# A change to a kernel

A Trainium2 kernel in raw Bass. Each change is traced through the code before it is run; then its result is given, and at the end why.

## The inputs

From the reference program:

~~~python
D_MODEL = 1024
BATCH = 1
SEQ = 256
DEPTH = 1
SC_WIDTH = D_MODEL // 4
SC_GROUPS = 4
SC_KERNEL = 3
SB_HEAD_DIM = 64
SB_HEADS = (D_MODEL // 4) // SB_HEAD_DIM
SB_WIDTH = SB_HEADS * SB_HEAD_DIM
SB_BLOCK = 128
SSM_INNER = D_MODEL // 2
SSM_HEAD_DIM = 64
SSM_HEADS = SSM_INNER // SSM_HEAD_DIM
SSM_GROUPS = 2
SSM_STATE = 64
SSM_CONV = 4
SSM_CHUNK = 256
SSM_CONV_DIM = SSM_INNER + 2 * SSM_GROUPS * SSM_STATE
N_BRANCH = 3
FFN_HIDDEN = -(-8 * D_MODEL // (3 * 256)) * 256
NORM_EPS = 1e-6
N_MOD = 6
PROJ_SIZES = (SC_WIDTH, SC_WIDTH, SC_WIDTH,
              SB_WIDTH, SB_WIDTH, SB_WIDTH,
              SSM_INNER, SSM_CONV_DIM, SSM_HEADS,
              D_MODEL, D_MODEL, D_MODEL)
IN_PROJ = sum(PROJ_SIZES)
MIX_WIDTH = D_MODEL
ATTN_WIDTH = MIX_WIDTH // 2
POOL_WIDTH = MIX_WIDTH - ATTN_WIDTH
N_HEADS = 8
HEAD_DIM = ATTN_WIDTH // N_HEADS
DILATED_BRANCHES = ((128, 1), (512, 4), (2048, 16))
MAX_SPAN = 2048
Q_BLOCK = 128
POOL_WINDOWS = (2, 4, 8, 16)
def setup_inputs(seed=0):
    out = dict(first_inputs(seed))
    for name, value in second_inputs(seed + 1).items():
        if name != "x":
            out[name + "_2"] = value
    return out
def setup_inputs(seed=0):
    import zlib
    import numpy as np
    out = dict(_drawn_inputs(seed))
    spreads = {}
    factors = {'ssm_conv_b': 8.0,
     'ssm_d': 6.394,
     'ssm_norm_w': 4.662,
     'b_ada_2': 5.412,
     'norm1_g_2': 5.341,
     'pool_scale_2': 3.599,
     'norm2_g_2': 3.697}
    for name, (base, spread) in spreads.items():
        noise = np.random.default_rng([zlib.crc32(name.encode()), seed]).standard_normal(out[name].shape)
        drawn = base * np.exp(spread * noise) if base else spread * noise
        out[name] = __import__('jax').numpy.asarray(drawn.astype(out[name].dtype))
    for name, factor in factors.items():
        out[name] = (out[name] * factor).astype(out[name].dtype)
    return out
~~~

## The kernel

This version passes the check below. Parts that the changes do not touch are left out, as marked.

~~~python
from collections import deque
from contextlib import ExitStack
import numpy as np
import concourse.bass as bass
from concourse import mybir
ALU = mybir.AluOpType
ACT = mybir.ActivationFunctionType
F32 = mybir.dt.float32
F32R = mybir.dt.float32r
U32 = mybir.dt.uint32
X = mybir.AxisListType.X
P = 128
D = 1024
T = 256
NT = T // P
KC = D // P
# ... lines 17 to 31 left out
ORDER = [("xbc", j) for j in range(3)] + [("sc", j) for j in range(3)] + [("qk", 0), ("qk", 1), ("v", 0)]
ORDER += [("z", 0), ("z", 1)] + [("gl", j) for j in range(12)]
ORDER += [("br", j) for j in range(4)] + [("wo", j) for j in range(4)]
# ... lines 35 to 65 left out
for _name, _n in (("c", 8), ("c2", 8), ("mod_b", 96), ("g_pre_mix", 8), ("g_pre_ffn", 8), ("g_post_mix", 8),
                  ("g_post_ffn", 8), ("norm1", 8), ("norm2", 8), ("ssm_b", 6), ("ssm_w", 24), ("sc_w", 6),
                  ("ssm_norm", 4), ("pool_scale", 4), ("ssm_d", 4), ("dt_b", 8), ("a_log", 8),
                  ("ident", P), ("tri", P), ("ones", P), ("suffix", P), ("w_dt", 64),
# ... lines 70 to 75 left out
def build(nc, stream, mod_w, small, x, band, final_g, experts, out):
    with ExitStack() as ctx:
# ... lines 78 to 105 left out
        mT_flat = sb("mT", KC * T)
        mT = mT_flat[:, :].rearrange("p (k t) -> p k t", k=KC)
# ... lines 108 to 116 left out
        ps = ctx.enter_context(nc.psum_tensor("ps", [P, 8, 512], F32))
        BM, BX = 2, 7
# ... lines 119 to 125 left out
        def c_(name, a=0, b=None):
            lo, hi = SMALL[name]
            return sm[:, lo + a:(hi if b is None else lo + b)]
# ... lines 129 to 141 left out
        def early_bank(j):
            return (BM, BX, BM, BM)[j]
# ... lines 144 to 152 left out
        xbc = cut(areaA, 1554, 6, T)
# ... lines 154 to 163 left out
        x_tok = cut(areaB, 8192, NT, 512)
# ... lines 165 to 173 left out
        hT_h, hT_l = rounded("hT_h", "mT", 0, KC, T), rounded("hT_l", "hT", 0, KC, T)
# ... lines 175 to 212 left out
        dve_step, act_step = sem("dve_step"), sem("act_step")
# ... lines 214 to 220 left out
        diag_ready, row_mm, row_ready = sem("diag_ready"), sem("row_mm"), sem("row_ready")
        dt_mm, dt_lin, dt_exp, dt_one, dt_log, a_exp, a_ready = (
            sem("dt_mm"), sem("dt_lin"), sem("dt_exp"), sem("dt_one"), sem("dt_log"), sem("a_exp"), sem("a_ready"))
        conv_done, xbc_ready = sem("conv_done"), sem("xbc_ready")
# ... lines 225 to 227 left out
        acs_mm, dec_arg, dec_exp, xs_T, x_tok_ready, bc_mm, w_ready, y_mm = (
            sem("acs_mm"), sem("dec_arg"), sem("dec_exp"), sem("xs_T"), sem("x_tok_ready"), sem("bc_mm"),
# ... lines 230 to 232 left out
        merged = sem("merged")
# ... lines 234 to 325 left out
        def _(pe):
            mm = nc.tensor.matmul
            def arrived(kind, j):
                u = AT[kind, j]
                if kind == "wq":
                    pe.wait_ge(query_in[j], 16)
                    return query_w[j]
                if (kind, j) == ("wo2", 2):
                    pe.wait_ge(wo2_in, 16)
                    return spare[:, :]
                pe.wait_ge(w_in[u % RING], 16 * (u // RING + 1))
                return slot[u % RING]
# ... lines 338 to 348 left out
            def mod_units(*ms):
                for m in ms:
                    pe.wait_ge(mod_summed, m + 1)
                    if m in MOD_READS:
                        pe.wait_ge(mod_read, MOD_EARLY // 2 + MOD_READS.index(m))
                    elif m in (4, 6):
                        pe.wait_ge(mod_read, (1, 3)[m // 2 - 2])
                    mod_sum_over_partitions(m)
# ... lines 357 to 389 left out
            def proj_T(kind, j):
                w = arrived(kind, j)
                gemm_T(w, bank_free(), hT).then_inc(unit_done, 1)
            def transposes(n):
                for t in range(NT):
                    pe.wait_ge(xn_ready, NT * n + t + 1)
                    for k in range(KC):
                        last = nc.tensor.transpose(ps[:, B3 + k // 2, (k % 2) * T + t * P:(k % 2) * T + (t + 1) * P],
                                                   xn[:, t, k * P:(k + 1) * P], c_("ident"))
# ... lines 399 to 407 left out
            def broadcast_half(n, h):
                pe.wait_ge(diag_ready, n + 1)
                if 2 * n + h > 0:
                    pe.wait_ge(row_ready, 2 * n + h)
                mm(ps[:, BX, :], c_("ones"), (diag2 if n == 4 else diag)[:, 512 * h:512 * h + 512], start=True, stop=True)\
                    .then_inc(row_mm, 1)
            def broadcast_row(n):
                for h in range(2):
                    broadcast_half(n, h)
            def wide(kind, j, lhs):
                w = arrived(kind, j)
                bank = B3 + 2 * (j // 2)
                for t in range(NT):
                    for k in range(4):
                        kk = 4 * (j % 2) + k
                        last = mm(ps[:, bank + t, :], lhs[:, kk, t * P:(t + 1) * P], w[:, 512 * k:512 * k + 512],
                                  start=(kk == 0), stop=(kk == KC - 1))
                last.then_inc(unit_done, 1)
            pe.wait_ge(small_in, 16)
            mod_units(0, 1)
            transposes(0)
            def xbc_part(j, *ks):
                w = arrived("xbc", j)
                for b in range(2):
                    for k in ks:
                        pe.wait_ge(hT_act, k + 1)
                        at = (b * KC + k) * P
                        last = mm(ps[:, (0, 1, BX)[j], b * T:(b + 1) * T], w[:, at:at + P], hT[:, k, :],
                                  start=(k == 0 and b == 0), stop=(k == KC - 1), skip_group_check=True)
                if KC - 1 in ks:
                    last.then_inc(unit_done, 1)
            xbc_part(0, 0, 1)
            mod_units(2, 3)
            xbc_part(0, 2, 3)
            mod_units(4, 5)
            xbc_part(1, 0, 1, 2, 3)
            xbc_part(0, 4, 5)
            xbc_part(1, 4, 5)
            mod_units(6, 7)
            pe.wait_ge(mod_read, 2)
            xbc_part(2, 0, 1)
            xbc_part(0, 6, 7)
            xbc_part(1, 6, 7)
            xbc_part(2, 2, 3, 4, 5, 6, 7)
            evacs[0] = 3
            proj_T("sc", 0)
            pe.wait_ge(evac, 3)
            for t in range(NT):
                for k in range(KC):
                    last = mm(ps[:, BX, 8 * t:8 * t + 8], hT[:, k, t * P:(t + 1) * P],
                              c_("w_dt", 8 * k, 8 * k + 8), start=(k == 0), stop=(k == KC - 1))
            last.then_inc(dt_mm, 1)
            for j in range(1, 3):
                proj_T("sc", j)
            for j in range(2):
                proj_T("qk", j)
            w = arrived("v", 0)
            bank = bank_free()
            for t in range(NT):
                for k in range(KC):
                    last = mm(ps[:, bank, t * T:(t + 1) * T], hT[:, k, t * P:(t + 1) * P], w[:, k * T:(k + 1) * T],
                              start=(k == 0), stop=(k == KC - 1))
            last.then_inc(unit_done, 1)
            def sb_scores(h, part, stop):
                r = slice(64 * (h % 2), 64 * (h % 2) + 64)
                q, k = qk[r, h // 2, :], qk[r, 2 + h // 2, :]
                if part == 0:
                    return mm(ps[:, B3 + h, 0:T], k[:, 0:P], q[:, :], start=True, stop=stop)
                return mm(ps[:, B3 + h, T:T + P], k[:, P:T], q[:, P:T], start=True, stop=stop)
            pe.wait_ge(evac, 8)
            for h in range(4):
                sb_scores(h, 0, True)
                last = sb_scores(h, 1, True)
            last.then_inc(sb_z, 1)
            for j in range(2):
# ... lines 483 to 490 stand in the diff
                        sb_scores(h, 0, False)
                        mm(ps[:, B3 + h, P:T], c_("ones"), sbl[:, h, T:T + P], start=False, stop=False)
                        mm(ps[:, B3 + h, 0:T], c_("suffix"), sbl[:, h, 0:T], start=False, stop=True)
# ... lines 494 to 508 stand in the diff
                    acs = ps[:, BX, 0:16]
                    mm(acs[:, 0:8], c_("tri"), dtb[:, 16:24], start=True, stop=True)
                    mm(acs[:, 8:16], c_("ones"), dtb[:, 16:24], start=True, stop=False)
                    mm(acs[:, 8:16], c_("tri"), dtb[:, 24:32], start=False, stop=True).then_inc(acs_col_mm, 1)
                if j == 6:
                    pe.wait_ge(acs_read, 1)
                    pe.wait_ge(sb_att, 1)
                    pe.wait_ge(evac, 9)
                    for h in range(4):
                        r = slice(64 * (h % 2), 64 * (h % 2) + 64)
                        o = ps[r, BX, (h // 2) * T:(h // 2) * T + T]
                        mm(o, v1[:, 0, 64 * h:64 * h + 64], sba[:, h, 0:T], start=True, stop=True)
                        last = mm(o[:, P:T], v1[:, 1, 64 * h:64 * h + 64], sba[:, h, T:T + P], start=False, stop=True,
                                  skip_group_check=True)
                    last.then_inc(sb_out, 1)
                    pe.wait_ge(a_ready, 2)
                    lo = SMALL["tri"][0]
                    for h in range(8):
                        o = ps[:, B3 + h // 2, (h % 2) * T:(h % 2) * T + T]
                        mm(o, a_rep[:, h, :], sm[:, lo:lo + T], start=True, stop=True)
# ... lines 529 to 535 stand in the diff
                        r = slice(64 * g, 64 * g + 64)
                        mm(ps[:, B3 + g, 0:T], xbc[r, 4, 0:P], xbc[r, 5, :], start=True, stop=True)
                        last = mm(ps[:, B3 + g, T:T + P], xbc[r, 4, P:T], xbc[r, 5, P:T], start=True, stop=True)
                    last.then_inc(bc_mm, 1)
                if j == 8:
                    pe.wait_ge(w_ready, 16)
                    for h in range(8):
                        r = slice(64 * (h % 2), 64 * (h % 2) + 64)
                        b = h // 2
                        o = ps[r, B3 + 2 + b // 2, (b % 2) * T:(b % 2) * T + T]
                        mm(o, x_tok[:, 0, 64 * h:64 * h + 64], decay[:, h, 0:T], start=True, stop=True)
                        last = mm(o[:, P:T], x_tok[:, 1, 64 * h:64 * h + 64], decay[:, h, T:T + P], start=False, stop=True,
                                  skip_group_check=True)
                    last.then_inc(y_mm, 1)
                if j == 9:
                    pe.wait_ge(ysq_ready, 1)
                    pe.wait_ge(sb_y, 1)
                    for g in range(2):
                        for b in range(2):
# ... lines 555 to 561 stand in the diff
                if j == 1:
                    pe.wait_ge(yms, 1)
                    pe.wait_ge(evac, 23)
                if j >= 2:
                    pe.wait_ge(merged, j - 1)
                w = arrived("br", j)
                banks = (3, 4, 5) if j % 2 == 0 else (6, 7, 0)
                at = 0
                for n, (y, kc) in enumerate(((ya, 2), (yb, 2), (yc, 4))):
                    for b in range(2):
                        for k in range(kc):
                            last = mm(ps[:, banks[n], b * T:(b + 1) * T], w[:, at:at + P], y[:, k, :],
# ... lines 574 to 590 stand in the diff
                    last.then_inc(y_tile, 1)
            def tile_transposes(n, t):
                pe.wait_ge(xn_ready, NT * n + t + 1)
                for k in range(KC):
                    last = nc.tensor.transpose(ps[:, B3 + t + 2 * (k // 4), (k % 4) * P:(k % 4 + 1) * P],
                                               xn[:, t, k * P:(k + 1) * P], c_("ident"))
                    if t == 1 and k % 4 == 3:
                        last.then_inc(x_T, 2)
            tile_transposes(1, 0)
            mod_units(*range(20, 24))
            tile_transposes(1, 1)
            def gate_up(j, bank):
                gemm3_T(parts("gu", j), bank).then_inc(unit_done, 1)
            def down(w, first, final):
                for a in range(2):
                    for b in range(2):
                        f, t = (b, a) if final else (a, b)
                        for n in range(2):
                            cols_f = slice(f * D + 512 * n, f * D + 512 * n + 512)
                            last = mm3(ps[:, B3 + 2 * n + t, :],
                                       [v[:, f, t * P:(t + 1) * P] for v in (hid_h, hid_l)],
                                       [v[:, cols_f] for v in w], first and f == 0, final and f == 1,
                                       skip_group_check=True)
                    if final and a == 0:
                        last.then_inc(y_tile, 1)
                last.then_inc(unit_done, 1)
            def first_two(kind, new):
                both = (parts(kind, 0), parts(kind, 1))
                for k in (0, 4, 1, 5, 2, 6, 3, 7):
                    hT_chunk(new, k)
                    for j, w in enumerate(both):
                        for b in range(2):
                            at = (b * KC + k) * P
                            last = mm3(ps[:, j, b * T:(b + 1) * T], [v[:, at:at + P] for v in w],
                                       [v[:, k, :] for v in hT_parts], k == 0 and b == 0, k == KC - 1,
                                       skip_group_check=True)
                        if k == KC - 1:
                            last.then_inc(unit_done, 1)
            first_two("gu", 1)
            pe.wait_ge(hid_ready, 1)
            gate_up(2, 0)
            mod_units(*range(24, MOD_FRONT))
            pe.wait_ge(hid_ready, 2)
            down(parts("dn", 0), True, False)
            gate_up(3, 1)
            with pe.Fori(2, PAIRS) as i:
                def parts_of(n):
                    u0 = AT["gu", 4] + n
                    pe.wait_ge(lo_dve, 3 * i + (u0 - SPLIT0 + 1 - 6))
                    pe.wait_ge(lo_pool, 3 * i + (u0 - SPLIT0 + 1 - 6))
                    return w_hi[u0 % RING], w_lo[u0 % RING]
                w = parts_of(0)
                pe.wait_ge(hid_ready, 2 * i - 1)
                gemm3_T(w, 0).then_inc(unit_done, 1)
                for n in range(2):
                    pe.wait_ge(mod_summed, 2 * i + (25 + n))
                    mod_sum_over_partitions(n, [ps[:, BM, bass.ds(4 * i + (48 + 2 * n + b), 1)] for b in range(2)])
                w = parts_of(1)
                pe.wait_ge(hid_ready, 2 * i)
                down(w, False, False)
                gemm3_T(parts_of(2), 1).then_inc(unit_done, 1)
            broadcast_half(1, 0)
            mod_units(46, 47)
            broadcast_half(1, 1)
            pe.wait_ge(hid_ready, FB)
            down(parts("dn", PAIRS - 1), False, True)
            tile_transposes(2, 0)
            tile_transposes(2, 1)
            evacs[0] = 24
            first_two("qk2", 2)
            for j in range(2, 4):
                w = parts("qk2", j)
                pe.wait_ge(evac, 23 + j - 1)
                gemm3_T(w, j % 2).then_inc(unit_done, 1)
            def token_part(kind, j, t, bank):
                w = parts(kind, j)
                for k in range(4):
                    kk = 4 * j + k
                    last = mm3(ps[:, bank, :], [v[:, kk, t * P:(t + 1) * P] for v in hT_parts],
                               [v[:, 512 * k:512 * k + 512] for v in w], kk == 0, kk == KC - 1)
# ... lines 671 to 683 left out
            def att_transposes(b):
# ... lines 685 to 690 left out
                for n in range(4):
                    for m in range(3):
                        at = 2048 * (1 - b) + 384 * n + P * m
                        last = nc.tensor.transpose(flat[:, at:at + P], pnrm[b][:, n, P * m:P * m + P], c_("ident"))
                last.then_inc(at_T, 1)
            def att_values(b):
# ... lines 697 to 701 left out
                for n in range(4):
                    h = 4 * b + n
                    r = slice(64 * (h % 2), 64 * (h % 2) + 64)
                    o = ps[r, BX, (n // 2) * T:(n // 2) * T + T]
# ... lines 706 to 715 left out
            broadcast_half(2, 0)
            att_scores(1)
            broadcast_half(2, 1)
# ... lines 719 to 729 left out
            token_part("v2", 0, 1, BX).then_inc(unit_done, 1)
# ... lines 731 to 737 left out
            token_part("v2", 1, 1, BX).then_inc(unit_done, 1)
            def wo2_part(j, t, ks=range(4)):
                w = arrived("wo2", j)
                lhs = pool_T if j % 2 else mT
# ... lines 742 to 761 left out
            def transposes_of(t):
                pe.wait_ge(xn_ready, NT * 3 + t + 1)
                for k in range(KC):
                    last = nc.tensor.transpose(ps[:, B3 + t + 2 * (k // 4), (k % 4) * P:(k % 4 + 1) * P],
                                               xn[:, t, k * P:(k + 1) * P], c_("ident"))
                    if k % 4 == 3:
                        last.then_inc(x_T, 2)
            def first_query(t):
                w = arrived("wq", 0)
# ... lines 771 to 789 left out
            broadcast_half(3, 0)
            wo2_part(2, 1).then_inc(unit_done, 1)
            broadcast_half(3, 1)
            broadcast_half(4, 0)
            broadcast_half(4, 1)
# ... lines 795 to 799 left out
            def sub_scores(h):
# ... lines 801 to 805 left out
                for t in range(NT):
                    for p in range(2):
                        last = mm(ps[:, (BM, BX)[h % 2], (2 * t + p) * P:(2 * t + p + 1) * P],
# ... lines 809 to 811 left out
            def head_query(h):
                w = arrived("wq", h)
# ... lines 814 to 829 left out
            for h in range(1, HEADS):
# ... lines 831 to 834 left out
                if h == 3:
                    pe.wait_ge(s_ready, 2)
                    broadcast_half(5, 0)
                    expert_sums(n, n + 3)
                    broadcast_half(5, 1)
# ... lines 840 to 846 left out
        def _(act):
# ... lines 848 to 870 left out
            def square_root(n, w):
                act.wait_ge(mean_sq, n + 1)
                A(stat[:, 32 + 2 * (n % 8):32 + 2 * (n % 8) + w], stat[:, 48 + 2 * (n % 8):48 + 2 * (n % 8) + w],
                  ACT.Sqrt).then_inc(root, 1)
            def hT_part(n):
                for k in range(KC if n == 0 else 4):
                    act.wait_ge(x_T, KC // 2 * n + (k // 2 + 1 if n == 0 else 2 * (k // 4) + 2))
                    src = transposed(n, k)
                    act.wait_ge(col_ready, 2 * (k // 2) + 2 if n == 0 else (8, 10, 11, 15)[n])
                    scale, bias = (cols[:, c + k:c + k + 1] for c in (16 * n, 16 * n + 8))
                    A(by_tile(hT[:, k, :]), src, ACT.Identity, scale=scale, bias=bias).then_inc(hT_act, 1)
                    if n in (1, 2):
                        A(by_tile(hT_h[:, k, :]), src, ACT.Identity, scale=scale, bias=bias).then_inc(hTh_act, 1)
            def hT_tile(t):
                act.wait_ge(col_ready, 15)
                for k in range(KC):
                    act.wait_ge(x_T, KC // 2 * (3 + t) + 2 * (k // 4) + 2)
                    A(hT[:, k, t * P:(t + 1) * P], ps[:, B3 + t + 2 * (k // 4), (k % 4) * P:(k % 4 + 1) * P],
                      ACT.Identity, scale=cols[:, 48 + k:49 + k], bias=cols[:, 56 + k:57 + k]).then_inc(hT_act, 1)
            def copy_out(kind, j, dst, func=ACT.Identity, scale=1.0, bank=0, w=512):
                act.wait_ge(unit_done, DONE(kind, j))
                src = ps[:, bank, :].rearrange("p (b t) -> p b t", b=2)
                A(dst, src, func, scale=scale).then_inc(evac, 1)
            def split_hi(u, i=0):
                act.wait_ge(w_in[u % RING], i * 16 + 16 * (u // RING + 1))
                if u >= SPLIT0 + RING:
                    act.wait_ge(unit_done, i * RING + (u - RING + 1))
                A(w_hi[u % RING], slot[u % RING], ACT.Identity).then_inc(hi_ready, 1)
            def half_copy(n, h, half):
                act.wait_ge(row_mm, 2 * n + h + 1)
                A(half, ps[:, BX, :], ACT.Identity).then_inc(row_ready, 1)
            def row_copy(n, halves):
                for h in range(2):
                    half_copy(n, h, halves[h])
            gate_halves = [gate_row[:, 0:512], gate_row[:, 512:1024]]
            act.wait_ge(c_in, 16)
            A(cols[:, 48:64], c_("c", 0, 16), ACT.Silu).then_inc(c_silu, 1)
            act.wait_ge(x_in, 16)
            squares(0, [x_sb[:, t, :] for t in range(NT)], [xn[:, t, :] for t in range(NT)])
            square_root(0, 2)
            act.wait_ge(small_in, 16)
            A(dtb[:, 32:40], c_("a_log"), ACT.Exp).then_inc(a_exp, 1)
            hT_part(0)
            n = 0
            for j in range(3):
                copy_out("xbc", j, xbc_raw[:, 2 * j:2 * j + 2, 3:], bank=(0, 1, BX)[j])
                n += 1
            for j in range(3):
                copy_out("sc", j, sc[:, 2 * j:2 * j + 2, :], bank=n % 2)
                n += 1
            act.wait_ge(dt_lin, 2)
            A(dtb[:, 64:80], dtb[:, 48:64], ACT.Exp, scale=-1.0).then_inc(dt_exp, 1)
            act.wait_ge(dt_one, 1)
            A(dtb[:, 96:112], dtb[:, 80:96], ACT.Ln).then_inc(dt_log, 1)
            for j in range(2):
                copy_out("qk", j, qk[:, 2 * j:2 * j + 2, :], scale=(0.125 if j == 0 else 1.0), bank=n % 2)
                n += 1
            copy_out("v", 0, v1, bank=n % 2)
            n += 1
            z4 = ps[:, B3:B3 + 4, 0:384]
            act.wait_ge(sb_z, 1)
            step(A(sbl, z4, ACT.Abs))
            step.wait()
            step(A(sbl, sbl, ACT.Exp, scale=-1.0))
            step.wait()
            A(sbl, sbl, ACT.Ln, bias=1.0).then_inc(sb_log, 1)
            for b in range(6):
                act.wait_ge(conv_done, b + 1)
                A(xbc[:, b, :], xbc[:, b, :], ACT.Silu, bias=c_("ssm_b", b, b + 1)).then_inc(xbc_ready, 1)
            for j in range(2):
                copy_out("z", j, zg[:, 2 * j:2 * j + 2, :], func=ACT.Silu, bank=n % 2)
                n += 1
# ... lines 943 to 954 stand in the diff
                if j == 6:
                    for hh in range(2):
                        act.wait_ge(dec_arg, 8 * hh + 8)
                        A(decay[:, 4 * hh:4 * hh + 4, :], decay[:, 4 * hh:4 * hh + 4, :], ACT.Exp)\
                            .then_inc(dec_exp, 1)
                if j == 9:
                    act.wait_ge(yms, 1)
                    A(ysq[:, 0:2, :], ysq[:, 0:2, :], ACT.Sqrt).then_inc(yroot, 1)
            row_copy(0, gate_halves)
            act.wait_ge(merged, 4)
            split_hi(SPLIT0)
            A(stat[:, 46:47], c_("ones", 0, 1), ACT.Sqrt)
            act.wait_ge(unit_done, DONE("wo", 1))
            y_square(1, 0, 0)
            y_square(1, 1, 0)
            act.wait_ge(y_tile, 1)
            y_square(1, 0, 1)
            y_square_root(1, 0)
            x_squares(1, 0)
            x_square_root(1, 0)
            act.wait_ge(unit_done, DONE("wo", 3))
            y_square(1, 1, 1)
            y_square_root(1, 1)
            x_squares(1, 1)
            x_square_root(1, 1)
            split_hi(SPLIT0 + 1)
            hT_part(1)
            split_hi(SPLIT0 + 2)
            for f in range(2):
                act.wait_ge(unit_done, DONE("gu", f))
                A(sg[:, f, :], ps[:, f, 0:T], ACT.Silu).then_inc(silu_done, 1)
                split_hi(SPLIT0 + 3 + f)
            with act.Fori(1, PAIRS) as i:
                for f in range(2):
                    act.wait_ge(unit_done, 3 * i + (AT["gu", 2 + f] - 3 + 1))
                    act.wait_ge(hid_ready, 2 * i + (f - 1))
                    A(sg[:, f, :], ps[:, f, 0:T], ACT.Silu).then_inc(silu_done, 1)
                    if f == 0:
                        split_hi(SPLIT0 + 5 - 3, i)
                        split_hi(SPLIT0 + 6 - 3, i)
                    else:
                        split_hi(SPLIT0 + 7 - 3, i)
            act.wait_ge(gated, 4)
            row_copy(1, gate_halves)
            A(stat[:, 46:47], c_("ones", 0, 1), ACT.Sqrt)
            act.wait_ge(y_tile, 2)
            for b in range(2):
                y_square(2, 0, b)
            y_square_root(2, 0)
            act.wait_ge(unit_done, DONE("dn", PAIRS - 1))
            for b in range(2):
                y_square(2, 1, b)
            y_square_root(2, 1)
            x_squares(2, 0)
            x_squares(2, 1)
            x_square_root(2, 0)
            x_square_root(2, 1)
            split_hi(AT["qk2", 2])
            hT_part(2)
            for j in range(4):
                copy_out("qk2", j, qk2[:, 2 * j:2 * j + 2, :], bank=j % 2)
                split_hi(AT["qk2", 3] + j)
            split_hi(AT["v2", 1])
            def token_major(kind, dst, banks):
                act.wait_ge(unit_done, DONE(kind, 1))
                for t in range(NT):
                    A(dst[:, t, :], ps[:, banks[t], :], ACT.Identity).then_inc(evac, 1)
            def att_exp(b):
                act.wait_ge(at_max, b + 1)
                for n in range(4):
                    for t, (lo, hi) in enumerate(((0, P), (P, 384))):
                        A(pnrm[b][:, n, lo:hi], pexp[:, n, lo:hi], ACT.Exp, scale=0.125,
                          bias=stat[:, 4 * t + n:4 * t + n + 1]).then_inc(at_exp, 1)
            def pT_copy(b):
# ... lines 1029 to 1032 left out
                A(pT, flat_ps[:, at:at + 1536].rearrange("p (a b) -> p a b", a=4), ACT.Identity).then_inc(at_pT, 1)
            def o_copy(b):
                act.wait_ge(at_pv, b + 1)
                A(mT[:, 2 * b:2 * b + 2, :], ps[:, BX, :].rearrange("p (b t) -> p b t", b=2), ACT.Identity)\
# ... lines 1037 to 1044 left out
            A(pooled, flat_ps[:, 0:1024].rearrange("p (a b) -> p a b", a=4), ACT.Identity).then_inc(pool_ev, 1)
            pT_copy(0)
            act.wait_ge(pool_out, 1)
            for g in range(4):
                A(pool_T[:, g, :], flat_ps[:, g * T:(g + 1) * T], ACT.Identity,
                  scale=c_("pool_scale", g, g + 1)).then_inc(act_step if g < 3 else pool_y, 1)
            step.n += 3
            token_major("v2", v2, (BM, BX))
# ... lines 1053 to 1064 left out
            A(cut(qh[:, 0, :], 0, 2, T)[:, :, 0:P], cut(ps[:, 0, :], 0, 2, T)[:, :, 0:P], ACT.Identity)\
                .then_inc(q_first, 1)
            act.wait_ge(s_first_mm, 1)
            A(score[0][:, 0:T], ps[:, BM, 0:T], ACT.Identity).then_inc(s_first, 1)
            row_copy(3, scale_row)
            row_copy(4, shift_row)
            def score_copy(h):
# ... lines 1072 to 1074 left out
                A(score[h], ps[:, (BM, BX)[h % 2], :], ACT.Identity).then_inc(s_ready, 1)
            def head_copy(h):
# ... lines 1077 to 1079 left out
                A(qh[:, h % 2, :], ps[:, h % 2, :], ACT.Identity).then_inc(evac, 1)
# ... lines 1081 to 1084 left out
            def weigh(n):
# ... lines 1086 to 1092 left out
                step(A(weight, weight, ACT.Identity, scale=gate_h[h % 2][:, t, n % TOPK:n % TOPK + 1]))
# ... lines 1094 to 1096 left out
                A(spread_w[n // FEW % 2][:, n % FEW, :], c_("ident"), ACT.Identity, scale=weight)\
# ... lines 1098 to 1103 left out
            A(cut(qh[:, 0, :], 0, 2, T)[:, :, P:T], cut(ps[:, 0, :], 0, 2, T)[:, :, P:T], ACT.Identity).then_inc(evac, 1)
            act.wait_ge(s_mm, 1)
            A(score[0][:, T:2 * T], ps[:, BM, T:2 * T], ACT.Identity).then_inc(s_ready, 1)
# ... lines 1107 to 1136 left out
            A(xn[:, 1, 512:], y_tmp[:, 0:512], ACT.Identity, scale=stat[:, 45:46]).then_inc(last_out, 1)
# ... lines 1138 to 1208 left out
        def _(dve):
# ... lines 1210 to 1302 left out
            def mod_units(m0, m1, between=None):
                for m in range(m0, m1, 2):
                    if m == 0:
                        dve.wait_ge(c_silu, 1)
                    elif m >= 4:
                        dve.wait_ge(mod_used, m - 2 if m < MOD_EARLY else max(MOD_EARLY, m - 6))
                    for n in range(2):
                        dve.wait_ge(*mod_arrived(m + n))
                    vec = cols[:, 48 + 8 * (m // 24):56 + 8 * (m // 24)]
                    for at, ins in enumerate(mod_products([mod_place(m), mod_place(m + 1)], sum_place(m), vec,
                                                          step.wait)):
                        step(ins)
                        if at == 3 and between:
                            between()
# ... lines 1317 to 1327 left out
            def modulation(m0, m1):
# ... lines 1329 to 1331 left out
                dve.wait_ge(mod_read, MOD_EARLY // 2 + MOD_READS.index(m1))
            ident8 = c_("ident").unsqueeze(1).to_broadcast([P, 8, P])
# ... lines 1334 to 1343 left out
            mod_units(0, 2)
            normalise_input()
            mod_units(2, 4, lambda: early_columns(0))
            mod_units(4, 6, lambda: early_columns(1))
            early_columns(2)
            mod_units(6, 8)
            early_columns(3)
            for k in range(4):
                for b in range(6):
                    w = c_("ssm_w", 4 * b + k, 4 * b + k + 1)
                    if k == 0:
                        if b % 2 == 0:
                            dve.wait_ge(evac, b // 2 + 1)
                        step(V.tensor_scalar(xbc[:, b, :], xbc_raw[:, b, 0:T], w, None, ALU.mult))
                    else:
                        step.wait(5)
                        ins = V.scalar_tensor_tensor(out=xbc[:, b, :], in0=xbc_raw[:, b, k:k + T], scalar=w,
                                                     in1=xbc[:, b, :], op0=ALU.mult, op1=ALU.add)
                        if k < 3:
                            step(ins)
                        else:
                            ins.then_inc(conv_done, 1)
                if k == 2:
                    step.wait()
            dt, a, ea = dtb[:, 0:16], dtb[:, 16:32], dtb[:, 32:40]
            mag, e, u, l, lin = dtb[:, 48:64], dtb[:, 64:80], dtb[:, 80:96], dtb[:, 96:112], dtb[:, 112:128]
            dve.wait_ge(dt_mm, 1)
            step(V.tensor_tensor(lin.rearrange("p (t h) -> p t h", t=NT),
                                 ps[:, BX, 0:16].rearrange("p (t h) -> p t h", t=NT),
                                 c_("dt_b").unsqueeze(1).to_broadcast([P, NT, 8]), ALU.add))
            step.wait()
            V.scalar_tensor_tensor(out=mag, in0=lin, scalar=-1.0, in1=lin, op0=ALU.mult, op1=ALU.max)\
                .then_inc(dt_lin, 1)
            V.tensor_scalar(lin, lin, 0.0, None, ALU.max).then_inc(dt_lin, 1)
            mod_units(8, 10)
            dve.wait_ge(dt_exp, 1)
            V.tensor_scalar(u, e, 1.0, None, ALU.add).then_inc(dt_one, 1)
            dve.wait_ge(dt_one, 1)
            step(V.scalar_tensor_tensor(out=dtb[:, 128:144], in0=u, scalar=-1.0, in1=e, op0=ALU.add,
                                        op1=ALU.subtract))
            step(V.reciprocal(dtb[:, 144:160], u))
            step.wait()
            step(V.scalar_tensor_tensor(out=dtb[:, 160:176], in0=dtb[:, 128:144], scalar=-1.0, in1=dtb[:, 144:160],
                                        op0=ALU.mult, op1=ALU.mult))
            dve.wait_ge(dt_log, 1)
            dve.wait_ge(dt_lin, 2)
            step(V.tensor_tensor(lin, lin, l, ALU.add))
            step.wait()
            step(V.tensor_tensor(dt, lin, dtb[:, 160:176], ALU.add))
            step.wait()
            dve.wait_ge(a_exp, 1)
            V.scalar_tensor_tensor(out=a.rearrange("p (t h) -> p t h", t=NT),
                                   in0=dt.rearrange("p (t h) -> p t h", t=NT), scalar=-1.0,
                                   in1=ea.unsqueeze(1).to_broadcast([P, NT, 8]), op0=ALU.mult, op1=ALU.mult)\
                .then_inc(a_ready, 1)
            dve.wait_ge(a_ready, 1)
            V.tensor_copy(a_rep, a.unsqueeze(2).to_broadcast([P, 16, P])).then_inc(a_ready, 1)
            dve.wait_ge(evac, 6)
            step(V.tensor_tensor(cx[:, :, 2:], sc[:, 2:4, :], sc[:, 4:6, :], ALU.mult))
            step.wait()
            for k in range(3):
                for b in range(2):
                    w = c_("sc_w", 3 * b + k, 3 * b + k + 1)
                    if k == 0:
                        step(V.tensor_scalar(ya[:, b, :], cx[:, b, 0:T], w, None, ALU.mult))
                    else:
                        step.wait(1)
                        step(V.scalar_tensor_tensor(out=ya[:, b, :], in0=cx[:, b, k:k + T], scalar=w,
                                                    in1=ya[:, b, :], op0=ALU.mult, op1=ALU.add))
            step.wait()
            V.tensor_tensor(ya, ya, sc[:, 0:2, :], ALU.mult).then_inc(ya_ready, 1)
            mod_units(10, 12)
            z4 = ps[:, B3:B3 + 4, 0:384]
            dve.wait_ge(sb_log, 1)
            for h in range(4):
                step(V.scalar_tensor_tensor(out=sbl[:, h, :], in0=ps[:, B3 + h, 0:384], scalar=0.0,
                                            in1=sbl[:, h, :], op0=ALU.max, op1=ALU.add))
            step.wait()
# ... lines 1422 to 1432 stand in the diff
            dve.wait_ge(acs_mm, 1)
            dve.wait_ge(acs_read, 1)
            for h in range(8):
                col = ps[:, B3 + h // 2, (h % 2) * T:(h % 2) * T + T]
                V.scalar_tensor_tensor(out=decay[:, h, 0:T], in0=col, scalar=dtb[:, 176 + h:177 + h],
                                       in1=c_("ssm_bias", 0, T), op0=ALU.subtract, op1=ALU.add).then_inc(dec_arg, 1)
                V.scalar_tensor_tensor(out=decay[:, h, T:384], in0=col[:, P:T], scalar=dtb[:, 184 + h:185 + h],
                                       in1=c_("ssm_bias", T, 384), op0=ALU.subtract, op1=ALU.add)\
                    .then_inc(dec_arg, 1)
            dve.wait_ge(bc_mm, 1)
            for h in range(8):
                if h % 4 == 0:
                    dve.wait_ge(dec_exp, h // 4 + 1)
                for t, (lo, hi) in enumerate(((0, T), (T, 384))):
                    V.scalar_tensor_tensor(out=decay[:, h, lo:hi], in0=decay[:, h, lo:hi],
                                           scalar=dt[:, 8 * t + h:8 * t + h + 1], in1=ps[:, B3 + h // 4, lo:hi],
                                           op0=ALU.mult, op1=ALU.mult).then_inc(w_ready, 1)
            mod_units(22, 24)
            dve.wait_ge(y_mm, 1)
            for b in range(4):
                step(V.scalar_tensor_tensor(out=yc[:, b, :], in0=xbc[:, b, :], scalar=c_("ssm_d", b, b + 1),
                                            in1=ps[:, B3 + 2 + b // 2, (b % 2) * T:(b % 2) * T + T],
                                            op0=ALU.mult, op1=ALU.add))
            step.wait()
            step(V.tensor_tensor(yc, yc, zg, ALU.mult))
            step.wait()
            V.tensor_tensor(ysq, yc, yc, ALU.mult).then_inc(ysq_ready, 1)
            dve.wait_ge(ysum_mm, 1)
            V.tensor_scalar(ysq[:, 0:2, :], ps[:, BX, :].rearrange("p (b t) -> p b t", b=2), 1.0 / (2 * P), EPS, ALU.mult,
                            ALU.add).then_inc(yms, 1)
            dve.wait_ge(yroot, 1)
            step(V.reciprocal(ysq[:, 0:2, :], ysq[:, 0:2, :]))
            step.wait()
            for b in range(4):
                ins = V.scalar_tensor_tensor(out=yc[:, b, :], in0=yc[:, b, :], scalar=c_("ssm_norm", b, b + 1),
                                             in1=ysq[:, b // 2, :], op0=ALU.mult, op1=ALU.mult)
                if b < 3:
                    step(ins)
            step.wait()
            ins.then_inc(yc_ready, 1)
            modulation(8, 20)
            step(V.tensor_tensor(modT[:, 16:24], modT[:, 16:24], c_("g_post_mix"), ALU.mult))
            step.wait()
            spread(0, modT[:, 16:24])
            step(V.scalar_tensor_tensor(out=cols[:, 16:24], in0=modT[:, 32:40], scalar=1.0, in1=c_("g_pre_ffn"),
                                        op0=ALU.add, op1=ALU.mult))
            V.tensor_copy(cols[:, 24:32], modT[:, 24:32]).then_inc(col_ready, 2)
            mod_units(24, 26)
            for j in range(4):
                dve.wait_ge(unit_done, DONE("br", j))
                if j == 0:
                    dve.wait_ge(evac, 23)
                banks = (3, 4, 5) if j % 2 == 0 else (6, 7, 0)
                pr = prod[3 * (j % 2):3 * (j % 2) + 3]
                for n in range(3):
                    step(V.tensor_tensor(pr[n], ps[:, banks[n], :].rearrange("p (b t) -> p b t", b=2),
                                         gates[:, 8 * n + 2 * j:8 * n + 2 * j + 2, :], ALU.mult))
                step.wait()
                step(V.tensor_tensor(pr[0], pr[0], pr[1], ALU.add))
                step.wait()
                V.tensor_tensor(mT[:, 2 * j:2 * j + 2, :], pr[0], pr[2], ALU.add).then_inc(merged, 1)
            mod_units(26, MOD_FRONT)
            split_lo(SPLIT0)
            dve.wait_ge(row_ready, 2)
            gate_y(1, 0, 0)
            gate_y(1, 1, 0)
            residual_and_norm(1)
            split_lo(SPLIT0 + 1)
            hT_part(1)
            def hidden(f, i=0):
                dve.wait_ge(silu_done, i * 2 + (f + 1))
                up = ps[:, f, T:2 * T]
# ... lines 1505 to 1782 left out
            for n in range(8, EXPERTS_EACH):
# ... lines 1784 to 1808 left out
                if h < HEADS - 1:
                    at = (14, 17, 20, 23) if h == 0 else (3, 7, 11, 15)
                    if k in at[0::2]:
                        route_keys(h + 1, at.index(k) // 2)
                    if k in at[1::2]:
                        route_pairs(h + 1, at.index(k) // 2)
# ... lines 1815 to 1843 left out
def _constants():
    p, c = np.arange(P)[:, None], np.arange(P)[None, :]
    key, wide = np.arange(P)[:, None], np.arange(T)[None, :]
    strict = np.concatenate([key < wide, key < np.arange(P)[None, :]], 1)
    loose = np.concatenate([key <= wide, key <= np.arange(P)[None, :]], 1)
    dist = np.concatenate([p - c, P + p - wide], 1)
# ... lines 1850 to 1858 left out
    return {
        "ident": p == c, "tri": p <= c, "ones": np.ones((P, P)), "suffix": p >= c,
# ... lines 1861 to 1864 left out
def kernel(**inputs):
# ... lines 1866 to 1876 left out
    part = {n: w_in[:, at[i]:at[i + 1]] for i, n in enumerate(("sc", "q", "k", "v", "z", "xbc", "dt", "gl"))}
# ... lines 1878 to 1880 left out
    kinds = {
        "xbc": _t_units(part["xbc"]), "sc": _t_units(part["sc"]),
# ... lines 1883 to 1886 left out
        "wo": _m_units(f["w_o"]), "gu": gu,
# ... lines 1888 to 1927 left out
~~~

## The check

Each version is built for the chip and then run in the instruction-level simulator with its race detector on. The run must end, and the outputs must be finite and agree with the reference within bounds. A version can fail by a data race, a semaphore race, a deadlock, NaN or inf, wrong values, a read of memory that it has not written, or a refusal by the build. The simulator fills memory that was never written with NaN and refuses most reads of bytes that still belong to an earlier tile.

## Change 1, to the kernel above

~~~diff
--- before.py
+++ after.py
@@ -483,8 +483,8 @@
                 proj_T("z", j)
             for j in range(12):
                 proj_T("gl", j)
-                if j == 3:
-                    mod_units(*range(8, 12))
+                if j in (0, 3, 10):
+                    mod_units(*range(8 + 4 * (0, 3, 10).index(j), 12 + 4 * (0, 3, 10).index(j)))
                 if j == 2:
                     pe.wait_ge(sb_lk, 1)
                     for h in range(4):
@@ -494,15 +494,15 @@
                         sb_scores(h, 1, False)
                         last = mm(ps[:, B3 + h, T:T + P], c_("suffix"), sbl[:, h, T:T + P], start=False, stop=True)
                     last.then_inc(sb_sum, 1)
-                if j == 4:
-                    for t in range(NT):
-                        pe.wait_ge(xbc_ready, 6)
-                        if t:
-                            pe.wait_ge(x_tok_ready, t)
-                        for b in range(4):
-                            last = nc.tensor.transpose(ps[:, BX, b * P:(b + 1) * P], xbc[:, b, t * P:(t + 1) * P],
-                                                       c_("ident"))
-                        last.then_inc(xs_T, 1)
+                if j in (3, 4):
+                    t = j - 3
+                    pe.wait_ge(xbc_ready, 6)
+                    if t:
+                        pe.wait_ge(x_tok_ready, t)
+                    for b in range(4):
+                        last = nc.tensor.transpose(ps[:, BX, b * P:(b + 1) * P], xbc[:, b, t * P:(t + 1) * P],
+                                                   c_("ident"))
+                    last.then_inc(xs_T, 1)
                 if j == 5:
                     pe.wait_ge(a_ready, 1)
                     pe.wait_ge(x_tok_ready, NT)
@@ -529,7 +529,6 @@
                         last = mm(o[:, P:T], a_rep[:, 8 + h, :], c_("tri"), start=False, stop=True,
                                   skip_group_check=True)
                     last.then_inc(acs_mm, 1)
-                    mod_units(*range(12, 16))
                 if j == 7:
                     pe.wait_ge(dec_arg, 16)
                     for g in range(2):
@@ -555,7 +554,6 @@
                             last = mm(ps[:, BX, g * T:(g + 1) * T], c_("ones"), ysq[:, 2 * g + b, :], start=(b == 0),
                                       stop=(b == 1))
                     last.then_inc(ysum_mm, 1)
-            mod_units(*range(16, 20))
             pe.wait_ge(ya_ready, 1)
             pe.wait_ge(yc_ready, 1)
             for j in range(4):
@@ -574,17 +572,17 @@
                                       start=(k == 0), stop=(k == kc - 1))
                             at += P
                 last.then_inc(unit_done, 1)
-            pe.wait_ge(merged, 4)
             for j in range(2):
+                pe.wait_ge(merged, 3 + j)
                 wide("wo", j, mT)
                 broadcast_half(0, j)
-            wo_rest = [arrived("wo", j) for j in (2, 3)]
             for t in range(NT):
                 for j in range(2):
+                    w = arrived("wo", 2 + j)
                     for k in range(4):
                         kk = 4 * j + k
                         last = mm(ps[:, B3 + 2 + t, :], mT[:, kk, t * P:(t + 1) * P],
-                                  wo_rest[j][:, 512 * k:512 * k + 512], start=(kk == 0), stop=(kk == KC - 1))
+                                  w[:, 512 * k:512 * k + 512], start=(kk == 0), stop=(kk == KC - 1))
                     if t == 1:
                         last.then_inc(unit_done, 1)
                 if t == 0:
@@ -943,12 +941,12 @@
             for j in range(12):
                 copy_out("gl", j, gates[:, 2 * j:2 * j + 2, :], func=ACT.Sigmoid, bank=n % 2)
                 n += 1
+                if j in (3, 4):
+                    act.wait_ge(xs_T, j - 2)
+                    A(x_tok[:, j - 3, :], ps[:, BX, :], ACT.Identity).then_inc(x_tok_ready, 1)
                 if j == 4:
                     act.wait_ge(sb_arg, 1)
                     A(sba, sba, ACT.Exp).then_inc(sb_att, 1)
-                    for t in range(NT):
-                        act.wait_ge(xs_T, t + 1)
-                        A(x_tok[:, t, :], ps[:, BX, :], ACT.Identity).then_inc(x_tok_ready, 1)
                 if j == 6:
                     act.wait_ge(sb_out, 1)
                     A(yb, ps[:, BX, :].rearrange("p (b t) -> p b t", b=2), ACT.Identity).then_inc(sb_y, 1)
@@ -1422,11 +1420,11 @@
             dve.wait_ge(late_in, 16)
             V.tensor_tensor(sbl, sbl, c_("sb_keep").unsqueeze(1).to_broadcast([P, 4, 384]), ALU.mult)\
                 .then_inc(sb_lk, 1)
-            mod_units(12, 16)
+            mod_units(12, 18)
             dve.wait_ge(sb_sum, 1)
             V.tensor_tensor(sba, z4, c_("sb_bias").unsqueeze(1).to_broadcast([P, 4, 384]), ALU.add)\
                 .then_inc(sb_arg, 1)
-            mod_units(16, 20)
+            mod_units(18, 20)
             dve.wait_ge(acs_col_mm, 1)
             V.tensor_copy(dtb[:, 176:192], ps[:, BX, 0:16]).then_inc(acs_read, 1)
             mod_units(20, 22)
~~~

### Trace

1. Hunks in order.
   - PE `gl` loop: `mod_units` 8–11, 12–15 and 16–19 now run at j = 0, 3 and 10 (previously j = 3, j = 6 and after the loop). Touches bank BM = 2, `mod_summed`, `mod_used`.
   - PE transposes of `xbc` into BX = 7: t = 0 at j = 3, t = 1 at j = 4. Semaphores `xs_T`, `x_tok_ready`.
   - The j = 6 call and the post-loop call of `mod_units` are removed.
   - PE `wo`: `pe.wait_ge(merged, 4)` becomes `pe.wait_ge(merged, 3 + j)` inside the loop. `arrived("wo", 2 + j)` moves into the t, j loop. Banks B3.., BX.
   - ACT: the `x_tok` copies are split over j = 3 and 4, ahead of the `sb_arg` wait.
   - DVE: `mod_units(12, 16)`/`(16, 20)` become `(12, 18)`/`(18, 20)`.

2. Does PE at j = 0 wait on DVE work that needs a later PE step? It needs `mod_summed` >= 12, so DVE must finish `mod_units(8, 10)` and `(10, 12)`. Before these DVE waits on `dt_mm`, `dt_exp`, `dt_log`, `a_exp` and `evac` 6. All come from PE or ACT work issued before `gl` 0. ACT's `dt_log` needs `dt_one`, which follows `mod_units(8, 10)` with no PE step between. No cycle shows here. The DMA issue order for the mod slices is left out.

3. PE at j = 3 needs `mod_summed` >= 16, from DVE m = 12 and 14. MOD_EARLY is left out. The printed uses (four early column groups, `MOD_EARLY // 2` reads) fit 8, so those trips wait on `mod_used` >= 8. DVE reaches them after `sb_log` and `late_in`, neither of which needs PE past the `sb_z` scores. The trip m = 16 waits on `mod_used` >= 10, which PE supplies at j = 0. This closes as well.

4. DVE now runs m = 16 before `sb_sum`. PE signals `sb_sum` at j = 2, before the j = 3 mod units, so DVE is not held by it. m = 18 needs `mod_used` 12 (j = 0), m = 20 needs 14 and m = 22 needs 16 (j = 3), m = 24 needs 18 and m = 26 needs 20 (j = 10). PE at j = 10 needs `mod_summed` 20, and DVE produces that before its `acs_col_mm` wait. Each supply comes ahead of its demand.

5. Is BX free at j = 3? Its previous content is the dt product, read by DVE into `lin`. `xbc_ready` >= 6 comes from ACT, which earlier waited `act.wait_ge(dt_lin, 2)`, and `dt_lin` follows a `step.wait()` on that read. The j = 2 sums write B3..B3+3, not BX. Closed by the `xbc_ready` wait.

6. The t = 1 transposes wait on `x_tok_ready` >= 1, signalled by ACT after `gl` 3 is copied and BX is read. ACT then waits `xs_T` >= 2, which PE gives at j = 4 with no need of `sb_arg`. At j = 5, `pe.wait_ge(x_tok_ready, NT)` guards BX before `acs`. The order is complete.

7. Could the earlier write of `x_tok` (areaB at 8192) land on something alive? The area map is left out. What the old position gained was `sb_arg`, which implies that the `sb_sum` reads finished. `xs_T` comes from a PE instruction after those matmuls, and matmuls complete in program order per the Trainium skill's TensorE page. PE also passed `mod_summed` 16, so DVE was past the `cx`, `sc` and `sb_lk` lines. No exposed reader appears on the printed lines.

8. Now `wo`. Does `wide("wo", 0, mT)` under `merged` >= 3 read finished data? It uses kk = 0..3, that is `mT` chunks written by DVE j = 0 and 1, covered by `merged` 2. `wide("wo", 1, ...)` reads kk = 4..7 and waits on `merged` >= 4. The operand side is sound.

9. Output banks of `wide` for j = 0, 1: `bank = B3 + 2 * (j // 2)`, banks 3 and 4 (B3's definition is left out; four banks lie between BM = 2 and BX = 7). Branch unit j = 2 used `(3, 4, 5)`, whose DVE reads precede `merged` = 3. Safe too.

10. Inside the same trip, after `wide("wo", 0, mT)`, stands `broadcast_half(0, j)` with j = 0. It writes `mm(ps[:, BX, :], c_("ones"), ...)`, all of bank 7. Branch unit j = 3 is odd, so its banks are `(6, 7, 0)`, and DVE reads them with `V.tensor_tensor(pr[n], ps[:, banks[n], :]..., ALU.mult)`. At n = 1 that is bank 7. The reads end before `merged` becomes 4.

11. Does anything else hold `broadcast_half(0, 0)` back?
    - Its waits are `diag_ready` >= 1 and, only for `2 * n + h > 0`, `row_ready`. For n = 0, h = 0 there is no `row_ready` wait.
    - The diagonal comes from `spread(0, modT[:, 16:24])`, issued on DVE before the branch loop. Its body is left out, but its position is before the j = 3 reads, so it cannot stand for their end.
    - `arrived("wo", 0)` is a wait on a weight arrival.
    - PE can have seen at most `merged` = 3, which DVE signals before it starts unit 3's products.

12. Run it by hand. PE issues br 3 into 6, 7, 0 and increments `unit_done`. DVE finishes j = 2, so `merged` = 3. DVE then waits for br 3 and multiplies from 6, then 7, then 0. PE passes `merged` >= 3, runs eight 512-column matmuls into 3 and 4, then overwrites bank 7. Nothing orders that write after DVE's read of bank 7. The old `pe.wait_ge(merged, 4)` ahead of the loop was exactly that order. The Trainium skill's PSUM page says two engines on one bank and quadrant at once raise a collision, and here the bytes themselves overlap.

13. Remaining: the second tile group writes B3+2+t, banks 5 and 6, after `merged` 4 from trip j = 1. `arrived("wo", 2 + j)` twice per unit only repeats a satisfied `wait_ge`. Bank 6 is therefore protected; bank 7 is the exposed one.

14. Weighing: the mod moves, the transposes and the ACT reordering close on their waits. One fault remains: an unordered PE write of BX against DVE's read of branch unit 3's bank 7. The missing order does not depend on timing, so the race detector should report it, before any value comparison. Wrong values would be a consequence if the overwrite lands early. The forecast is a data race in PSUM.

Verdict before the run: it fails with a data race (chance of passing: 4 in 100).

### Result

The version failed with a data race.

~~~text
PsumBankConflict: PSUM bank conflict (core 0): DVE READ(ps) and the earlier PE WRITE(ps) both use PSUM bank 7, partitions 0-31, and nothing orders them: the earlier instruction is PE instruction #600 and engine DVE is only synchronized with PE instructions through #591.
Prior Instruction I-932 :  PE Matmult wait:S[diag_ready]>=1 out=[dt.float32@ps_set+3584:[[4096, 128], [1, 512]]] in=[dt.float32@diag_set:[[1024, 128], [1, 512]], dt.float32@small_set+480:[[3504, 128], [1, 128]]] start_tensor_calc=True stop_tensor_calc=True tile_size=(128, 128) tile_position=(0, 0)  update:S[row_mm]++1
Current Instruction I-7283 : DVE TensorTensor out=[dt.float32@areaB_set+5120:[[9728, 128], [1, 512]]] in=[dt.float32@ps_set+3584:[[4096, 128], [1, 512]], dt.float32@gate_area_set+3584:[[6144, 128], [1, 512]]] op=AluOpType.mult  update:S[dve_step]++1
~~~

## Trying a fix

Steps 10 to 12 found it. PE #600 is `broadcast_half(0, 0)`: #592 to #599 are the eight matmuls of `wide("wo", 0, mT)`. DVE I-7283 is unit 3's n = 1 product, synchronized only through #591. The broadcast needs its own wait for `merged` 4.

~~~diff
--- before.py
+++ after.py
@@ -576,4 +576,5 @@
                 pe.wait_ge(merged, 3 + j)
                 wide("wo", j, mT)
+                pe.wait_ge(merged, 4)
                 broadcast_half(0, j)
             for t in range(NT):
~~~

DVE signals `merged` 4 after a `step.wait()` that covers unit 3's reads of banks 6, 7 and 0, so bank 7 is free before the broadcast. `wide("wo", 0, mT)` still starts at `merged` 3. No deadlock arises: unit 3 needs only the earlier `br` matmuls. The early `unit_done` increment follows the counted ones on PE. The remaining risk is a later fault hidden behind this one, including in left-out lines that reuse the weight slots; it looks small. Chance of passing: 91 in 100.

The patched version passed the check.

The pass confirms that a wait for `merged` 4 between `wide("wo", 0, mT)` and the broadcast clears the conflict, and that no later fault showed in the check; the patched version was not run on a chip. The patch cures the fault and keeps the early `wide("wo", 0, mT)`; only the broadcast's start before `merged` 4 is given up. Moving `broadcast_half(0, 0)` behind trip 1's own wait is another place to mend. The other hunks were not tested alone.

## Why change 1 failed

The deciding rule comes from the message and the Trainium skill's PSUM page: two engines on one bank and quadrant need an order between them. Before the change, `pe.wait_ge(merged, 4)` ahead of the `wo` loop gave it for both trips, for the operands in `mT` and for bank 7 alike. On a chip the missing order can raise `PSUM_COLLISION` or let the read take the broadcast's values in place of the branch output; not run.

The trace in hindsight. Steps 10 to 12 decided it, and they hold but for one clause of step 11, named below.

Step 7 holds in "DVE was past the `cx`, `sc` and `sb_lk` lines": `mod_summed` 16 is awaited in the j = 3 `mod_units`, and the order is right. The areaB map that would name other users is left out, so its closing covers printed readers only. Steps 3 and 4 rest on a guessed `MOD_EARLY` of 8, and step 9 on a left-out B3; the patched version keeps those moves and passes, so they are sound as far as the check goes. Step 11 rests on the unprinted `spread`; the message shows no ordering from it. Its "at most `merged` = 3" is wrong: the wait sets a floor, so PE is sure of 3 only, though the count may already be 4.

To carry over. When a wait ahead of a loop is lowered to a per-trip count, check it against every call in the trip: here the count fitted the operands of `wide`, but not the PSUM bank that the neighbouring broadcast overwrites.
